# A change to a kernel

A Trainium2 kernel in raw Bass. Each change is traced through the code before it is run; then its result is given, and at the end why.

## The inputs

From the reference program:

~~~python
D_MODEL = 1024
BATCH = 1
SEQ = 256
DEPTH = 2
N_MIXERS = 2
N_CONV_LAYERS = (DEPTH + 1) // 2
N_MLA_LAYERS = DEPTH // 2
N_DENSE_LAYERS = (DEPTH + 1) // 2
N_MOE_LAYERS = DEPTH // 2
CONV_WIDTH = 3
N_HEADS = 8
QK_NOPE_DIM = 128
QK_ROPE_DIM = 64
QK_HEAD_DIM = QK_NOPE_DIM + QK_ROPE_DIM
V_HEAD_DIM = 128
Q_LORA_RANK = 384
KV_LORA_RANK = 256
ROPE_THETA = 10000.0
Q_BLOCK = 128
D_FF_DENSE = 2816
N_EXPERTS = 8
TOP_K = 2
D_FF_EXPERT = 2048
EPS = 1e-6
DEPTH_2 = 1
CHUNK = 64
MEM_LEN = 256
FOX_HEADS = 8
FOX_HEAD_DIM = 64
FOX_WIDTH = FOX_HEADS * FOX_HEAD_DIM
POOL_WIDTH = D_MODEL - FOX_WIDTH
POOL_WINDOWS = (2, 4, 8, 16)
POOL_GROUPS = len(POOL_WINDOWS)
POOL_GROUP_DIM = POOL_WIDTH // POOL_GROUPS
IN_COLS = 3 * FOX_WIDTH + POOL_WIDTH + FOX_HEADS
MEM_HEADS = 4
MEM_HEAD_DIM = 128
MEM_WIDTH = MEM_HEADS * MEM_HEAD_DIM
D_FF = ((-(-8 * D_MODEL // 3) + 255) // 256) * 256
_drawn_inputs = setup_inputs
def setup_inputs(seed=0):
    out = dict(first_inputs(seed))
    for name, value in second_inputs(seed + 1).items():
        if name != "x":
            out[name + "_2"] = value
    return out
def setup_inputs(seed=0):
    import zlib
    import numpy as np
    out = dict(_drawn_inputs(seed))
    spreads = {}
    factors = {'mla_q_a_norm': 8.0,
     'mla_kv_a_norm': 6.504,
     'mla_q_norm': 8.0,
     'mla_k_norm': 7.701,
     'g_q_fox_2': 6.218,
     'g_k_fox_2': 8.0,
     'g_mem_q_2': 8.0,
     'g_mem_kv_2': 8.0,
     'g_q_mem_2': 8.0,
     'g_k_mem_2': 8.0,
     'g_ffn_2': 8.0}
    for name, (base, spread) in spreads.items():
        noise = np.random.default_rng([zlib.crc32(name.encode()), seed]).standard_normal(out[name].shape)
        drawn = base * np.exp(spread * noise) if base else spread * noise
        out[name] = __import__('jax').numpy.asarray(drawn.astype(out[name].dtype))
    for name, factor in factors.items():
        out[name] = (out[name] * factor).astype(out[name].dtype)
    return out
~~~

## The kernel

This version passes the check below. Parts that the changes do not touch are left out, as marked.

~~~python
from contextlib import ExitStack
import concourse.bass as bass
import numpy as np
from concourse import mybir
P = 128
F32 = mybir.dt.float32
F32R = mybir.dt.float32r
I32 = mybir.dt.int32
ALU = mybir.AluOpType
ACT = mybir.ActivationFunctionType
AX = mybir.AxisListType
D = 1024
KD = D // P
T = 2
S = T * P
# ... lines 16 to 32 left out
FOX_HEADS, FOX_DIM = 8, 64
FOX = FOX_HEADS * FOX_DIM
# ... lines 35 to 46 left out
C_END = C_SEL + FOX_HEADS * P
def shape_constants():
# ... lines 49 to 60 left out
    for h in range(FOX_HEADS):
# ... lines 62 to 123 left out
def build(nc, A, out, upto=None):
# ... lines 125 to 130 left out
    PARTS = ["conv", "ffn1", "mla", "moe", "fox", "mem", "ffn2"]
    parts = PARTS if upto is None else PARTS[:PARTS.index(upto) + 1]
    with ExitStack() as ctx:
        sems = {}
        def sem(name):
            if name not in sems:
                sems[name] = ctx.enter_context(nc.semaphore(name))
            return sems[name]
# ... lines 139 to 157 left out
        forget_w = sb("forget_w", [P, KD, FOX_HEADS])
        forget_hi = sb("forget_hi", [P, KD, FOX_HEADS], F32R)
        forget_lo = sb("forget_lo", [P, KD, FOX_HEADS], F32R)
        forget_b = sb("forget_b", [P, FOX_HEADS])
# ... lines 162 to 172 left out
        earlier = const[:, C_BEFORE:C_BEFORE + P]
# ... lines 174 to 205 left out
        region(mkv=[P, T, 2 * MEM], **memory,
               z=[P, T, 3 * FOX + HALF], fqT=[P, FOX_HEADS // 2, S], fkT=[P, FOX_HEADS // 2, S],
               mixed=[P, S], cs=[P, 6, T, FOX_HEADS], cT=[FOX_HEADS, S],
               f_ss=[P, T, 2 * FOX_HEADS], f_root=[P, T, 2 * FOX_HEADS], f_rinv=[P, T, 2 * FOX_HEADS],
# ... lines 210 to 218 left out
        bank = [ctx.enter_context(nc.psum_tensor(f"bank{i}", [P, HALF], F32)) for i in range(8)]
# ... lines 220 to 245 left out
        norm_parts = ["conv", "ffn1", "mla", "moe", "fox", "memkv", "mem", "ffn2"]
        per_norm, ffns = {p: 1 for p in norm_parts}, {"ffn1": 1, "ffn2": 1}
        heads = {"mla": HEADS, "fox": FOX_HEADS, "mem": MEM_HEADS}
# ... lines 249 to 268 left out
        ENDS2 = {"moe": 0, "fox": start_of["mem_q"], "mem": start_of["ffn2_up"]}.get(parts[-1], len(last))
# ... lines 270 to 272 left out
        GAIN_OF = {"conv": "norm_mix0", "ffn1": "norm_ffn0", "mla": "norm_mix1", "moe": "norm_ffn1", "fox": "g_mix_2",
# ... lines 274 to 312 left out
        def _(pool):
# ... lines 314 to 351 left out
            if "fox" in parts:
# ... lines 353 to 359 left out
        def _(act):
# ... lines 361 to 418 left out
            def attention(p, n_heads, blocks, scale, turn, value_part, filler=None):
                st, s_, p_, pT = M[p + "_st"], M[p + "_s"], M[p + "_p"], M[p + "_pT"]
                width = blocks[-1][1]
                def exps(h):
                    act.wait_ge(sem("scores_ready"), before(p, "scores_ready") + h + 1)
                    if h >= 2:
                        act.wait_ge(sem("pT_turned"), before(p, "pT_turned") + h - 1)
                    for t, (a, b) in enumerate(blocks):
                        ins = A_(p_[:, h % 2, a:b], s_[:, a:b], ACT.Exp, bias=st[:, h % 2, 1, t:t + 1],
                                 scale=scale, accum_out=st[:, h % 2, 2, t:t + 1])
                    ins.then_inc(sem("exps_done"), 1)
                def copy_turned(h):
                    act.wait_ge(sem("pT_turned"), before(p, "pT_turned") + h + 1)
                    if h >= 2:
                        act.wait_ge(sem("values_in_psum"), before(p, "values_in_psum") + h - 1)
                    A_(pT[:, h % 2, :], bank[7][:, :width], ACT.Copy).then_inc(sem("pT"), 1)
                def value_high(h):
                    act.wait_ge(sem("values_in_psum"), before(p, "values_in_psum") + h + 1)
                    dst, src = value_part(h, xT_hi)
                    A_(dst, src, ACT.Copy).then_inc(sem("value_high"), 1)
                def filled(h):
                    if filler:
                        filler(h)
                for i in range(-2, n_heads + 1):
                    for stage, h in ((turn, i + 2), (copy_turned, i), (value_high, i - 1), (filled, i), (exps, i + 1)):
                        if 0 <= h < n_heads:
                            stage(h)
# ... lines 446 to 490 left out
            if "mla" in parts:
# ... lines 492 to 565 left out
                attention("mla", HEADS, [(0, P), (P, 3 * P)], QK ** -0.5, turn,
# ... lines 567 to 620 left out
            if "fox" in parts:
# ... lines 622 to 624 left out
                norm("fox", x, x_ready["fox"], GAIN_OF["fox"], xT_hi, sumsq, root, lambda: w2.ahead(1 - AHEAD))
                act.wait_ge(sem("loaded_forget"), 32)
                A_(forget_hi[:, :, :], forget_w[:, :, :], ACT.Copy).then_inc(sem("forget_high"), 1)
                act.wait_ge(sem("rinv"), before("fox", "rinv") + 1)
# ... lines 629 to 648 left out
                for k in range(FOX_HEADS // 2):
# ... lines 650 to 657 left out
                def beside(h):
# ... lines 659 to 674 left out
                attention("fox", FOX_HEADS, [(0, P), (P, 3 * P)], FOX_DIM ** -0.5, lambda h: None, fox_value, beside)
# ... lines 676 to 689 left out
                act.wait_ge(sem("value_low"), before("fox", "value_low") + FOX_HEADS)
# ... lines 691 to 695 left out
            if "mem" in parts:
# ... lines 697 to 708 left out
                attention("mem", MEM_HEADS, [(0, S), (S, 2 * S)], MEM_DIM ** -0.5, lambda h: None,
# ... lines 710 to 714 left out
        def _(dve):
# ... lines 716 to 787 left out
            def attention(p, n_heads, blocks, scale, turn, add_bias, value_part, filler=None):
                st, s_, p_ = M[p + "_st"], M[p + "_s"], M[p + "_p"]
                def scores(h):
                    dve.wait_ge(sem("scores_in_psum"), before(p, "scores_in_psum") + h + 1)
                    if h:
                        dve.wait_ge(sem("exps_done"), before(p, "exps_done") + h)
                    add_bias(h, s_)
                    for t, (a, b) in enumerate(blocks):
                        ins = V.tensor_reduce(st[:, h % 2, 0, t:t + 1], s_[:, a:b], AX.X, ALU.max)
                    link(ins)
                    V.tensor_scalar(st[:, h % 2, 1, :], st[:, h % 2, 0, :], -scale, None, ALU.mult)\
                        .then_inc(sem("scores_ready"), 1)
                def probabilities(h):
                    dve.wait_ge(sem("exps_done"), before(p, "exps_done") + h + 1)
                    link(V.reciprocal(st[:, h % 2, 3, :], st[:, h % 2, 2, :]))
                    for t, (a, b) in enumerate(blocks):
                        ins = V.tensor_scalar(p_[:, h % 2, a:b], p_[:, h % 2, a:b], st[:, h % 2, 3, t:t + 1], None,
                                              ALU.mult)
                    ins.then_inc(sem("probs_ready"), 1)
                def value_low(h):
                    dve.wait_ge(sem("value_high"), before(p, "value_high") + h + 1)
                    lo_, src = value_part(h, xT_lo)
                    hi_, _ = value_part(h, xT_hi)
                    V.tensor_tensor(lo_, src, hi_.bitcast(F32), ALU.subtract).then_inc(sem("value_low"), 1)
                def filled(h):
                    if filler:
                        filler(h)
                for i in range(-2, n_heads + 1):
                    for stage, h in ((probabilities, i), (turn, i + 2), (scores, i + 1), (value_low, i - 1),
                                     (filled, i)):
                        if 0 <= h < n_heads:
                            stage(h)
# ... lines 820 to 884 left out
            if "mla" in parts:
# ... lines 886 to 971 left out
                attention("mla", HEADS, [(0, P), (P, 3 * P)], QK ** -0.5, turn, add_mask,
# ... lines 973 to 1120 left out
            if "fox" in parts:
                z, cs = M["z"], M["cs"]
                w2.ahead(-AHEAD)
                norm("fox", lambda: w2.ahead(1 - AHEAD))
# ... lines 1125 to 1131 left out
                V.tensor_copy(M["cT"][:, :], bank[7][:FOX_HEADS, :S]).then_inc(sem("forget_cT"), 1)
                w2.ahead(3)
                for t in range(T):
                    dve.wait_ge(sem("fox_head_squares"), t + 1)
                    V.tensor_reduce(M["f_ss"][:, t, :],
                                    M["fox_tmp"][:, t * 2 * FOX:(t + 1) * 2 * FOX].rearrange("p (h d) -> p h d", h=2 * FOX_HEADS),
                                    AX.X, ALU.add).then_inc(sem("fox_sums"), 1)
                dve.wait_ge(sem("forget_logits"), 1)
                for t in range(T):
                    ins = V.scalar_tensor_tensor(cs[:, 0, t, :], bank[7][:, S + t * FOX_HEADS:S + (t + 1) * FOX_HEADS],
# ... lines 1142 to 1146 left out
                for t in range(T):
                    zh = z[:, t, :2 * FOX].rearrange("p (h d) -> p h d", h=2 * FOX_HEADS)
# ... lines 1149 to 1153 left out
                def fox_group(j):
# ... lines 1155 to 1158 left out
                    ins.then_inc(sem("fox_vp_done"), 1)
                fox_group(2)
                dve.wait_ge(sem("forget_sum"), 1)
                summed = bank[7][:, :T * FOX_HEADS].rearrange("p (t h) -> p t h", t=T)
# ... lines 1163 to 1165 left out
                V.tensor_copy(M["cT"][:, :], bank[7][:FOX_HEADS, :S]).then_inc(sem("forget_cT"), 1)
                fox_group(3)
                def beside(h):
# ... lines 1169 to 1183 left out
                attention("fox", FOX_HEADS, [(0, P), (P, 3 * P)], FOX_DIM ** -0.5, lambda h: None, add_forget,
                          fox_value, beside)
# ... lines 1186 to 1202 left out
                residual("fox", w2, start_of["fox_out"] + 3)
            if "mem" in parts:
# ... lines 1205 to 1212 left out
                attention("mem", MEM_HEADS, [(0, S), (S, 2 * S)], MEM_DIM ** -0.5, lambda h: None, scale_scores,
# ... lines 1214 to 1218 left out
        def _(pe):
# ... lines 1220 to 1273 left out
            def out_beside(p, w):
                def beside(h):
# ... lines 1276 to 1279 left out
                return beside
# ... lines 1281 to 1327 left out
            def attention(p, n_heads, blocks, turn, score, value, filler=None):
                def probabilities(h):
                    pe.wait_ge(sem("probs_ready"), before(p, "probs_ready") + h + 1)
                    if h:
                        pe.wait_ge(sem("pT"), before(p, "pT") + h)
                    for at_, (a, b) in enumerate(blocks):
                        ins = turn_(bank[7][:, at_ * P:(at_ + 1) * P], M[p + "_p"][:, h % 2, a:b], ident)
                    ins.then_inc(sem("pT_turned"), 1)
                def scores(h):
                    if h:
                        pe.wait_ge(sem("scores_ready"), before(p, "scores_ready") + h)
                    score(h)
                def values(h):
                    pe.wait_ge(sem("pT"), before(p, "pT") + h + 1)
                    value(h)
                def filled(h):
                    if filler:
                        filler(h)
                for i in range(-2, n_heads + 1):
                    for stage, h in ((turn, i + 2), (scores, i + 1), (filled, i), (values, i - 1), (probabilities, i)):
                        if 0 <= h < n_heads:
                            stage(h)
# ... lines 1350 to 1388 left out
            if "mla" in parts:
# ... lines 1390 to 1442 left out
                def score(h):
# ... lines 1444 to 1451 left out
                def value(h):
# ... lines 1453 to 1461 left out
                CAUSAL = [(0, P), (P, 2 * P), (2 * P, 3 * P)]
                attention("mla", HEADS, CAUSAL, turn, score, value, out_beside("mla", W1))
# ... lines 1464 to 1541 left out
                        if c == 11:
                            turn_pick(JOB_PUT, e)
                        if c == 13:
                            turn_act(7, e, 2)
                    pe.wait_ge(sem("moe_pick"), 2 + e)
                    gather(8, e, 0)
                    gather(9, e, 1)
                    gates(JOB_GATE, e, e + 1)
                    for c in range(FE // 256):
                        if c == 1:
                            turn_act(11, e, 3)
                        if c == 0:
                            pe.wait_ge(sem("moe_drained"), PROLOGUE_JOBS + 8 + JOBS * e)
                        if c == 6:
                            pe.wait_ge(sem("moe_drained"), PROLOGUE_JOBS + 12 + JOBS * e)
                        wide(W1, MOE0 + 4 * EG + c, e, eth, etl, 2 * c, (4, 5), c == 0, c == FE // 256 - 1, tokens=1)
                pe.wait_ge(sem("moe_h"), T)
                pe.wait_ge(sem("moe_pick"), 1)
                gather(-4, 0, 0)
                gather(-3, 0, 1)
                gates(-2, 0, 0)
                turn_pick(-1, 0)
                with pe.Fori(0, E) as e:
                    expert(e)
                pe.wait_ge(sem("overflow_known"), 1)
                over = pe.value_load(overflow[0:1, 0:1], min_val=0, max_val=1)
                with pe.If(over > 0):
                    with pe.Fori(E, 2 * E) as e:
                        expert(e)
                pe.wait_ge(sem("moe_y"), 1 + E + over * E)
                pe.wait_ge(sem("moe_drained"), PROLOGUE_JOBS + E * JOBS + over * (E * JOBS))
                for n_, (t, half) in enumerate(((0, 0), (1, 0), (0, 1), (1, 1))):
                    scatter_into(bank[4 + n_], t, half).then_inc(sem("moe_last_scatter"), 1)
            if "fox" in parts:
                z, cs = M["z"], M["cs"]
                norm("fox", x, x_ready["fox"])
                free = [None, None, ("fox_qk_done", 1), ("fox_qk_done", 2)]
                def fox_group(j, between=None):
                    if free[j]:
                        pe.wait_ge(sem(free[j][0]), free[j][1])
                    group(W2, 2 * j, xT_hi, xT_lo, HALF, (2 * (j % 2), 2 * (j % 2) + 1), "fox" if j == 0 else None,
                          between)
                fox_group(0)
                norm("memkv", M["mem"], mem_ready)
                def forget_product():
                    pe.wait_ge(sem("xT_low"), before("memkv", "xT_low") + 4)
                    pe.wait_ge(sem("forget_low"), 1)
                    for k in range(KD):
                        ins = three(bank[7][:FOX_HEADS, :S], forget_hi[:, k, :], forget_lo[:, k, :], xT_hi[:, k, :],
                                    xT_lo[:, k, :], k == 0, k == KD - 1)
                    ins.then_inc(sem("forget_product"), 1)
                fox_group(1, forget_product)
                pe.wait_ge(sem("forget_cT"), 1)
                for t in range(T):
                    ins = turn_(bank[7][:, S + t * FOX_HEADS:S + (t + 1) * FOX_HEADS], M["cT"][:, t * P:(t + 1) * P],
                                ident[:FOX_HEADS, :FOX_HEADS])
                ins.then_inc(sem("forget_logits"), 1)
                fox_group(2)
                pe.wait_ge(sem("fox_heads_ready"), 2)
                for k in range(FOX_HEADS // 2):
                    if k >= 2:
                        pe.wait_ge(sem("fox_qkT"), k - 1)
                    for j in range(2):
                        for t in range(T):
                            c0 = j * FOX + k * P
                            ins = turn_(bank[4 + k % 2][:, (j * T + t) * P:(j * T + t + 1) * P], z[:, t, c0:c0 + P], ident)
                    ins.then_inc(sem("fox_pair_turned"), 1)
                pe.wait_ge(sem("forget_log"), 1)
                b = bank[7]
                ls = cs[:, 5, :, :]
                mm(b[:, 0:FOX_HEADS], upto_now, ls[:, 0, :], start=True, stop=True)
                mm(b[:, FOX_HEADS:2 * FOX_HEADS], ones, ls[:, 0, :], start=True, stop=False)
                mm(b[:, FOX_HEADS:2 * FOX_HEADS], upto_now, ls[:, 1, :], start=False, stop=True)\
                    .then_inc(sem("forget_sum"), 1)
                pe.wait_ge(sem("forget_sum_copied"), 1)
                for t in range(T):
                    ins = turn_(b[:FOX_HEADS, t * P:(t + 1) * P], cs[:, 0, t, :], ident)
                ins.then_inc(sem("forget_sum_turned"), 1)
                fox_group(3)
                pe.wait_ge(sem("forget_cT"), 2)
# ... lines 1622 to 1627 stand in the diff
                        row = 4 * (c % 2) + k
                        for t in range(T):
                            tok = slice(t * P, (t + 1) * P)
                            ins = three(bank[2 + 2 * for_v + t][:, :], M["memT_hi"][:, row, tok], M["memT_lo"][:, row, tok],
                                        wh[:, k * HALF:(k + 1) * HALF], wl[:, k * HALF:(k + 1) * HALF],
                                        row == 0, row == KD - 1)
                    if half:
                        ins.then_inc(W2.used, 1)
                def beside(h):
                    if h == 0:
                        pe.wait_ge(sem("fox_vp_done"), 2)
                        pe.wait_ge(sem("loaded_pool"), 32)
                        pe.wait_ge(sem("fox_qkT"), FOX_HEADS // 2)
                    if h < len(WINDOWS):
                        if h:
                            pe.wait_ge(sem("pool_mixed_copied"), h)
                        zp = z[:, :, 3 * FOX + h * P:3 * FOX + (h + 1) * P]
                        mm(bank[4][:, :S], zp[:, 0, :], M["bands"][:, h, 0, :], start=True, stop=False)
                        mm(bank[4][:, P:S], zp[:, 1, :], M["bands"][:, h, 1, P:], start=False, stop=True)\
                            .then_inc(sem("pool_mixed"), 1)
                    if 1 <= h <= len(WINDOWS):
                        pe.wait_ge(sem("pool_mixed_copied"), h)
                        if h > 1:
# ... lines 1651 to 1658 stand in the diff
                    qT, kT = M["fqT"][rows_, h // 2, :], M["fkT"][rows_, h // 2, :]
                    sel = const[:FOX_HEADS, C_SEL + h * P:C_SEL + (h + 1) * P]
                    for t, (a, keys) in enumerate(((0, P), (P, S))):
                        mm(bank[6][:, a:a + keys], qT[:, t * P:(t + 1) * P], kT[:, :keys], start=True, stop=False)
                        ins = mm(bank[6][:, a:a + keys], sel, M["cT"][:, :keys], start=False, stop=True)
                    ins.then_inc(sem("scores_in_psum"), 1)
                def value(h):
                    if h >= 4:
                        pe.wait_ge(sem("value_low"), before("fox", "value_low") + h - 3)
                    v = z[:, :, 2 * FOX + h * FOX_DIM:2 * FOX + (h + 1) * FOX_DIM]
                    o = bank[h // 2 % 2][FOX_DIM * (h % 2):FOX_DIM * (h % 2 + 1), :]
# ... lines 1670 to 1676 stand in the diff
                        for h in range(2):
                            for t in range(T):
                                ins = turn_(bank[4 + k][:, (h * T + t) * P:(h * T + t + 1) * P],
                                            src[:, t, (2 * k + h) * P:(2 * k + h + 1) * P], ident)
                        ins.then_inc(sem(name), 1)
                def before_out(c):
                    pe.wait_ge(sem("value_low"), before("fox", "value_low") + FOX_HEADS)
                    if c == 2:
                        pe.wait_ge(sem("mem_v_done"), 1)
                        pe.wait_ge(sem("mem_keys_ready"), 1)
                        turn_memory(M["mkv"], "mem_keys_turned")
                wide_all(W2, "fox_out", xT_hi, xT_lo, KD, before_out)
            if "mem" in parts:
                mkv, mq = M["mkv"], M["mq"]
                pe.wait_ge(sem("mem_kT"), MEM_HEADS // 2)
                norm("mem", x, x_ready["mem"])
                group(W2, start_of["mem_q"], xT_hi, xT_lo, HALF, (0, 1), "mem")
                pe.wait_ge(sem("mem_q_done"), 1)
                turn_memory(mq, "mem_queries_turned")
                def score_m(h):
                    pe.wait_ge(sem("mem_qT"), h // 2 + 1)
                    for t in range(T):
                        ins = mm(bank[6][:, t * S:(t + 1) * S], M["mqT"][:, h, t * P:(t + 1) * P], M["mkT"][:, h, :],
                                 start=True, stop=True)
                    ins.then_inc(sem("scores_in_psum"), 1)
                def value_m(h):
                    if h >= 2:
                        pe.wait_ge(sem("value_low"), before("mem", "value_low") + h - 1)
                    pT = M["mem_pT"][:, h % 2, :]
                    for m in range(T):
                        ins = mm(bank[VALUE_BANKS[h % 2]][:, :S], mkv[:, m, MEM + h * P:MEM + (h + 1) * P], pT[:, m * S:(m + 1) * S],
                                 start=(m == 0), stop=(m == T - 1))
                    ins.then_inc(sem("values_in_psum"), 1)
                attention("mem", MEM_HEADS, [(0, P), (S, S + P), (P, S), (S + P, 2 * S)], lambda h: None, score_m, value_m,
                          out_beside("mem", W2))
                out_rest("mem", W2, MEM // P // 2, MEM_HEADS)
            if "ffn2" in parts:
                ffn("ffn2", W2)
N_GAIN_LOADS = len(GAINS) - 1 + 2
def layout(inputs):
    const, bands = shape_constants()
    arrays = {n: np.ascontiguousarray(a) for n, a in inputs.items()}
    return arrays | {"shape_const": const, "shape_bands": bands}
def kernel(**inputs):
    import concourse.bacc as bacc
    from concourse.bass_utils import run_bass_kernel_spmd
    nc = bacc.Bacc("TRN2", target_bir_lowering=False, num_devices=1)
    arrays = {f"in_{n}": a for n, a in layout(inputs).items()}
    A = {n[3:]: nc.dram_tensor(n, a.shape, mybir.dt.from_np(a.dtype), kind="ExternalInput").ap()
         for n, a in arrays.items()}
    out = nc.dram_tensor("out_0", (1, S, D), F32, kind="ExternalOutput").ap()
    build(nc, A, out)
    return run_bass_kernel_spmd(nc, [arrays], core_ids=[0]).results[0]["out_0"]
~~~

## The check

Each version is built for the chip and then run in the instruction-level simulator with its race detector on. The run must end, and the outputs must be finite and agree with the reference within bounds. A version can fail by a data race, a semaphore race, a deadlock, NaN or inf, wrong values, a read of memory that it has not written, or a refusal by the build. The simulator fills memory that was never written with NaN and refuses most reads of bytes that still belong to an earlier tile. The race detector takes semaphore waits and drains, with what follows from them, as order. Queue order serves between TensorE's matmuls and transposes, except in the row-tile case below; on another engine it does not order a compute instruction's write after an earlier compute instruction's read, whatever the distance. It also counts as data races, when nothing orders them, two engines on one PSUM bank and 32-partition quadrant, reads included; two matmuls from different row tiles of one tiling mode into one bank and quadrant; and two Pool instructions in which different Q7 cores both read or both write the same 16 partitions, the cores being counted from each operand's start partition. A wait on an engine's compute instruction covers its earlier compute instructions. Most reads of SBUF or PSUM bytes last written under another tensor's name are refused, padding included.

## Change 1, to the kernel above

~~~diff
--- before.py
+++ after.py
@@ -1622,6 +1622,8 @@
                 def memory_product(quarter):
                     c, half, for_v = quarter // 2, quarter % 2, quarter // 4
                     wh, wl = weights(W2, start_of["mem_kv"] + c, 0)
+                    if quarter == 0:
+                        pe.wait_ge(sem("fox_vp_done"), 2)
                     if quarter == 4:
                         pe.wait_ge(sem("pool_low"), len(WINDOWS))
                     for k in (2 * half, 2 * half + 1):
@@ -1651,8 +1653,11 @@
                             pe.wait_ge(sem("pool_low"), h - 1)
                         mm(bank[5][:, :S], M["w_pool"][:, h - 1, :], M["mixed"][:, :], start=True, stop=True)\
                             .then_inc(sem("pool_mapped"), 1)
-                    if h != 4:
+                    if h not in (0, 4):
                         memory_product(h if h < 4 else h - 1)
+                def early_product(h):
+                    if h == 2:
+                        memory_product(0)
                 def score(h):
                     pe.wait_ge(sem("fox_qkT"), h // 2 + 1)
                     rows_ = slice(FOX_DIM * (h % 2), FOX_DIM * (h % 2 + 1))
@@ -1670,7 +1675,7 @@
                     pT = M["fox_pT"][:, h % 2, :]
                     mm(o[:, :S], v[:, 0, :], pT[:, :S], start=True, stop=False)
                     mm(o[:, P:S], v[:, 1, :], pT[:, S:], start=False, stop=True).then_inc(sem("values_in_psum"), 1)
-                attention("fox", FOX_HEADS, CAUSAL, lambda h: None, score, value, beside)
+                attention("fox", FOX_HEADS, CAUSAL, early_product, score, value, beside)
                 memory_product(7)
                 def turn_memory(src, name):
                     for k in range(MEM_HEADS // 2):
~~~

### Trace

1. The diff, in order.
 - Hunk 1: `memory_product(0)` gains `pe.wait_ge(sem("fox_vp_done"), 2)`. It reads `memT_hi`, `memT_lo` and the W2 slot of chunk `start_of["mem_kv"]`, and writes PSUM banks 2 and 3.
 - Hunk 2: `beside(0)` no longer calls a product. New `early_product(h)` calls `memory_product(0)` at h == 2.
 - Hunk 3: `early_product` replaces `lambda h: None` as TensorE's `turn` for fox.

2. Position in the loop. TensorE runs `(turn, i + 2), (scores, i + 1), (filled, i), (values, i - 1), (probabilities, i)`. At i=-2 the turn has h=0 and at i=-1 h=1, both empty. At i=0, h=2 gives quarter 0, then `scores(1)`, `beside(0)` without a product, and `probabilities(0)`. At i=1, turn(3) is empty and `beside(1)` runs quarter 1. Middle: `beside(4)` runs none and `beside(5)` runs quarter 4. Last: `beside(7)` runs quarter 6, then the call after attention runs 7. Each of quarters 0 to 7 runs once, in order.

3. Accumulation. Quarter 0 has c=0, half=0, for_v=0, rows 0 and 1, banks 2 and 3, with start at row 0. Quarter 1 has rows 2 and 3, quarters 2 and 3 rows 4 to 7, ending at row 7. Does anything enter banks 2 or 3 between? Scores use 6, pool products 4 and 5, turned probabilities 7, fox values `bank[h // 2 % 2]`, thus 0 and 1. Nothing clears the group's written bits.

4. Bank reuse. `fox_group(3)` used `2 * (3 % 2)`, banks 2 and 3, for its output. Before the change, `beside(0)` waited on `fox_vp_done` 2 before the product. The product now precedes that line but carries its own copy. VectorE increments once in `fox_group(2)` and once in `fox_group(3)`, so 2 means both drains. The bank conflict is closed by the added line.

5. The other waits passed over are `loaded_pool` 32, `fox_qkT` 4 and, for h=0, none in the pool branch. Pool weights are not operands of the product, and `fox_qkT` guards the transposes in banks 4 and 5. The pool matmul still stands after all of them in `beside(0)`.

6. Who orders the `memT` bytes? `norm("memkv", ...)` precedes `fox_group(1)`, whose `forget_product` waits for `before("memkv", "xT_low") + 4`. How many increments a norm makes is left out. The `fox_vp_done` wait at 2 also covers VectorE's earlier instructions, including any before `fox_group(3)`. The low part subtracts the high one, so ScalarE's writing is presumably upstream of that.

7. Can the move form a cycle? `fox_vp_done` reaches 2 in VectorE code ahead of its `attention` call. `fox_group(3)` there needs TensorE's group 3, already issued, and `forget_sum`, earlier still. No scores or probabilities are needed.

8. The weights call is harder: is chunk `mem_kv + 0` split before `scores(1)` is required? On ScalarE at i=0, `copy_turned(0)` precedes `filled(0)` and waits on TensorE's `probabilities(0)`, which formerly stood after product 0. A ScalarE split inside its `beside(0)` would have hung the passing code, so its part comes earlier.

9. VectorE at i=0 runs `probabilities(0)`, `scores(1)`, then `filled(0)`. A low split placed in its `beside(0)` would have worked formerly but would now wait behind `scores_in_psum` for head 1, which follows the product. The body is left out. The printed pieces are `w2.ahead(-AHEAD)`, `w2.ahead(1 - AHEAD)` and `w2.ahead(3)`; they read as `ahead(c)` preparing chunk c + AHEAD. Fox uses chunks 0 to 7, making this chunk 8, and `ahead(3)` already stands before groups 2 and 3. With lookahead of at least one, chunk 8 belongs to a call no later than `ahead(7)`, whose natural place is before attention. No printed line shows a cycle; the risk remains unproved.

10. Counts. Quarter 0 has half == 0 and makes no `W2.used` increment; quarter 1 still makes the first for this chunk. No increment moved. `scores(1)` still waits for `scores_ready` 1, which depends on head 0 scores issued at i=-1.

11. Legality. Operands, shapes and names are unchanged, and no space is added. TensorE writes land in issue order as the Trainium skill's PSUM page states, so quarter 1 accumulates after quarter 0.

12. Weighing. The riskiest access is the start-flagged write to banks 2 and 3, closed by `pe.wait_ge(sem("fox_vp_done"), 2)`. The remaining doubt is VectorE's unprinted split of chunk 8, which would show as a hang. The forecast is that the version passes.

Verdict before the run: it passes the check (chance of passing: 86 in 100).

### Result

The version passed the check.

## Why change 1 passed

A near version failed with a data race:

~~~text
PsumBankConflict: PSUM bank conflict (core 0): DVE READ(bank2) and the earlier PE WRITE(bank2) both use PSUM bank 2, partitions 0-31, and nothing orders them: the earlier instruction is PE instruction #4787 and engine DVE is only synchronized with PE instructions through #4774.
Prior Instruction I-7529 :  PE Matmult out=[dt.float32@bank2_set:[[512, 128], [1, 512]]] in=[dt.float32r@w_hi_set+512:[[8192, 128], [1, 512]], dt.float32r@memT_lo_set+256:[[2048, 128], [1, 128]]] start_tensor_calc=False stop_tensor_calc=False tile_size=(128, 128) tile_position=(0, 0) 
[cut]
~~~

From that version to this one:

~~~diff
--- before.py
+++ after.py
@@ -1623,4 +1623,6 @@
                     c, half, for_v = quarter // 2, quarter % 2, quarter // 4
                     wh, wl = weights(W2, start_of["mem_kv"] + c, 0)
+                    if quarter == 0:
+                        pe.wait_ge(sem("fox_vp_done"), 2)
                     if quarter == 4:
                         pe.wait_ge(sem("pool_low"), len(WINDOWS))
~~~

`memory_product(0)` starts the memory keys in banks 2 and 3, the banks that `fox_group(3)` filled through `(2 * (j % 2), 2 * (j % 2) + 1)` and VectorE then drains. Formerly the product stood in `beside(0)`, behind `pe.wait_ge(sem("fox_vp_done"), 2)`. The new `early_product` runs it in the turn stage at i = 0, before `scores(1)` and before that wait.

The line that keeps it right is the copy inside the product, under `if quarter == 0:`. VectorE reaches 2 only after `fox_group(3)`, ahead of its attention call, so the wait covers the drain and needs nothing from later TensorE work.

The near version lacks just those two lines. Its message pairs a DVE read of bank 2 with a PE matmult into bank 2 whose operands are `w_hi_set+512` and `memT_lo_set+256`: k = 1, row 1, first token block, which is quarter 0. DVE was synchronized with PE only through #4774 and the write is #4787. The read's instruction is cut. It is the `fox_group(3)` drain: the wait for `fox_vp_done` 2 alone removes the conflict, and group 1's reads of these banks were already waited for through `("fox_qk_done", 2)`. The deciding rule, two engines on one bank and quadrant with nothing ordering them, is in the message, and the Trainium skill's PSUM page states it for hardware.

The trace in hindsight. The forecast was right. Step 4 decided it: it named banks 2 and 3, the wait that the product had passed, and the added copy that closes the conflict. Recounted, its quarters, rows and banks in steps 2 and 3 hold. Step 5's list of the other waits passed over is incomplete: the product now also precedes the `scores_ready` wait and the `fox_qkT` 1 wait of `scores(1)`. The first guards the scores in bank 6 and the second the `fqT` and `fkT` operands, neither of which the product touches, so the forecast does not change. Step 6 inferred the memT order from an unprinted norm body, and step 9 guessed what `w2.ahead(c)` prepares and that chunk 8 is split before attention. The run shows no hang and no race in the simulator, but it does not show how those unprinted lines are written. The loop order in steps 8 and 9 matches the printed stage lists.

To carry over. When an accumulating matmul moves to an earlier stage on its queue, list the waits that it passes and check that each one guarding its PSUM banks against another engine's drain is repeated before it. Check also that the signal waited for needs nothing issued later on that queue.
